# A change to a kernel

A Trainium2 kernel in raw Bass. Each change is traced through the code before it is run; then its result is given, and at the end why.

## The inputs

From the reference program:

~~~python
D_MODEL = 1024
BATCH = 1
SEQ = 256
DEPTH = 2
ATT_HEADS = 4
ATT_HEAD_DIM = 64
ATT_WIDTH = ATT_HEADS * ATT_HEAD_DIM
DILATED_PATTERNS = ((128, 1), (512, 4), (2048, 16))
POOL_WINDOWS = (2, 4, 8, 16)
POOL_GROUP_DIM = 64
POOL_WIDTH = len(POOL_WINDOWS) * POOL_GROUP_DIM
DN_HEADS = 4
DN_HEAD_DIM = 128
DN_WIDTH = DN_HEADS * DN_HEAD_DIM
DN_CONV = 4
DN_CHUNK = 64
MIX_WIDTH = ATT_WIDTH + POOL_WIDTH + DN_WIDTH
IN_SPLITS = (ATT_WIDTH, ATT_WIDTH, ATT_WIDTH, POOL_WIDTH,
             DN_WIDTH, DN_WIDTH, DN_WIDTH, DN_WIDTH, DN_HEADS, DN_HEADS)
IN_WIDTH = sum(IN_SPLITS)
D_FF = 2816
ROPE_THETA = 10000.0
EPS = 1e-6
kernel_name = "hybrid_dilated_pool_deltanet_macaron"
_drawn_inputs = setup_inputs
def setup_inputs(seed: int = 0) -> dict:
    key = jax.random.key(seed)
    ks = jax.random.split(key, 24)
    nrm = lambda kk, shape, fan_in: jax.random.normal(kk, shape, jnp.float32) * (fan_in ** -0.5)
    gain = lambda kk, shape: 1.0 + 0.05 * jax.random.normal(kk, shape, jnp.float32)
    L = DEPTH
    x = jax.random.normal(ks[0], (BATCH, SEQ, D_MODEL), jnp.float32)
    positions = jnp.broadcast_to(jnp.arange(SEQ, dtype=jnp.int32), (BATCH, SEQ))
    dt = jnp.exp(jax.random.uniform(ks[12], (L, DN_HEADS), jnp.float32,
                                    math.log(1e-3), math.log(1e-1)))
    dt_bias = dt + jnp.log(-jnp.expm1(-dt))
    a_log = jnp.log(jax.random.uniform(ks[11], (L, DN_HEADS), jnp.float32, 1.0, 16.0))
    return {
        "x": x,
        "positions": positions,
        "ffn1_norm": gain(ks[1], (L, D_MODEL)),
        "ffn1_w_gate": nrm(ks[2], (L, D_MODEL, D_FF), D_MODEL),
        "ffn1_w_up": nrm(ks[3], (L, D_MODEL, D_FF), D_MODEL),
        "ffn1_w_down": nrm(ks[4], (L, D_FF, D_MODEL), D_FF),
        "mix_norm": gain(ks[5], (L, D_MODEL)),
        "w_in": nrm(ks[6], (L, D_MODEL, IN_WIDTH), D_MODEL),
        "pool_w": nrm(ks[7], (L, len(POOL_WINDOWS), POOL_GROUP_DIM, POOL_GROUP_DIM), POOL_GROUP_DIM),
        "pool_scale": gain(ks[8], (L, POOL_WIDTH)),
        "dn_conv_w": nrm(ks[9], (L, DN_CONV, 3 * DN_WIDTH), DN_CONV),
        "dn_a_log": a_log,
        "dn_dt_bias": dt_bias,
        "dn_out_norm": gain(ks[13], (L, DN_HEAD_DIM)),
        "w_out": nrm(ks[14], (L, MIX_WIDTH, D_MODEL), MIX_WIDTH),
        "ffn2_norm": gain(ks[15], (L, D_MODEL)),
        "ffn2_w_gate": nrm(ks[16], (L, D_MODEL, D_FF), D_MODEL),
        "ffn2_w_up": nrm(ks[17], (L, D_MODEL, D_FF), D_MODEL),
        "ffn2_w_down": nrm(ks[18], (L, D_FF, D_MODEL), D_FF),
        "final_norm": gain(ks[19], (D_MODEL,)),
    }
def setup_inputs(seed=0):
    import zlib
    import numpy as np
    out = dict(_drawn_inputs(seed))
    spreads = {}
    factors = {}
    for name, (base, spread) in spreads.items():
        noise = np.random.default_rng([zlib.crc32(name.encode()), seed]).standard_normal(out[name].shape)
        drawn = base * np.exp(spread * noise) if base else spread * noise
        out[name] = jnp.asarray(drawn.astype(out[name].dtype))
    for name, factor in factors.items():
        out[name] = (out[name] * factor).astype(out[name].dtype)
    return out
~~~

## The kernel

This version passes the check below. Parts that the changes do not touch are left out, as marked.

~~~python
import math
from contextlib import ExitStack
import numpy as np
import concourse.bass as bass
from concourse import mybir
F32 = mybir.dt.float32
F32R = mybir.dt.float32r
I32 = mybir.dt.int32
ALU = mybir.AluOpType
ACT = mybir.ActivationFunctionType
AX = mybir.AxisListType
P = 128
D_MODEL = 1024
SEQ = 256
DEPTH = 2
D_FF = 2816
EPS = 1e-6
HALVES = SEQ // P
KT = D_MODEL // P
# ... lines 20 to 25 left out
    layer, n = layer + n // 3, n % 3
# ... lines 27 to 41 left out
SLOTS = 6
# ... lines 43 to 48 left out
WITH_GATES = P + 4
# ... lines 50 to 53 left out
LAYER_PIECES = 2 * FFN_PIECES + MIX_PIECES
NEWTON_ENTRIES = 12 * DEPTH
# ... lines 56 to 60 left out
SLOT_USES = [2 * SLOT_USES_FFN + n for n in SLOT_USES_MIX]
# ... lines 62 to 115 left out
        at = C_POOL + g * (SEQ + P)
# ... lines 117 to 123 left out
    def __init__(self, sem, per_layer, start=0):
        self.sem, self.per_layer, self.start = sem, per_layer, start
    def at(self, layer, n):
        return self.sem, layer * self.per_layer + n + self.start
def build(nc, x, positions, ffn1_norm, ffn1_w_gate, ffn1_w_up, ffn1_w_down, mix_norm, w_in, pool_w,
# ... lines 129 to 131 left out
    with ctx:
        def sb(name, shape, dt=F32):
            return ctx.enter_context(nc.sbuf_tensor(name, shape, dt))
        def signal(name, per_layer=0, start=0):
            return Signal(ctx.enter_context(nc.semaphore(name)), per_layer, start)
        cst = sb("cst", [P, C_END])
        xr = sb("xr", [P, HALVES, D_MODEL])
        X = sb("X", [P, KT, 2, SEQ], F32R)
        Xh, Xl = X[:, :, 0, :], X[:, :, 1, :]
        raw = sb("raw", [P, SLOTS, D_MODEL])
        Wh = sb("Wh", [P, SLOTS, KT * WITH_GATES], F32R)
# ... lines 143 to 148 left out
        stat = sb("stat", [P, HALVES, 8])
# ... lines 150 to 172 left out
        big = sb("big", [P, HALVES, D_MODEL])
# ... lines 174 to 190 left out
        pooled = sb("pooled", [P, 2, SEQ])
        rB = pooled[:, 0, :]
        pw = sb("pw", [P, DEPTH, 2, POOL_DIM])
        pwl = sb("pwl", [P, 2, POOL_DIM])
        mx = sb("mx", [P, ATT_HEADS, 2])
        sm = sb("sm", [P, ATT_HEADS, 2])
        rc = sb("rc", [P, ATT_HEADS, 2])
        ost = sb("ost", [P, HALVES, 8, DN_HEADS])
        ga = sb("ga", [P, 20, 16])
        nrm_first = hid[0:DEPTH * KT, 1, 0:P]
        nrm_rest = hid[2 * DEPTH * KT:4 * DEPTH * KT, 1, 0:P]
        O, Vn = grow, LT
        g_hi, g_lo = ga[:, 9, 8:16].bitcast(F32R), ga[:, 10, 8:16].bitcast(F32R)
        grow_parts = [X0[:, 2 * i:2 * i + 2, :, :].rearrange("p k a (u t) -> p (k a u) t", t=P) for i in range(2)]
        def weights_of(h):
            return (pr[:, 0, :], pr[:, 1, :], qkr[:, 1, 0:3 * P], VT[:, 0:2, :].rearrange("p a t -> p (a t)")[:, 0:3 * P])[h]
        norm_w = VT[:, :, :].rearrange("p h t -> p (h t)")
        low = dec[:, :, :].rearrange("p (g a b) t -> p g a (b t)", g=2, a=2)
        Dsq = qkr[:, 0, :]
        R1, QS = Dm[:, 0:4, :], Dm[:, 4:8, :]
        Yf = PM
        def with_gates(t):
            a, b = (MIX_SLOTS[i] for i in GATE_PIECES)
            return t[:, a:b + 1:b - a, :].rearrange("p s (k c) -> p s k c", k=KT)
        gates_of = gate_raw[:, :, :, :].rearrange("p l k (s e) -> p l s k e", s=2)
        squares = [t[:, :, :].rearrange("p a t -> p (a t)") for t in (gact, hid)]
        bank = [ctx.enter_context(nc.psum_tensor(f"bank{i}", [P, NW], F32)) for i in range(8)]
        acc = [[bank[0], bank[1]], [bank[2], bank[3]]]
        gbank, ubank = [bank[4], bank[6]], [bank[5], bank[7]]
        xbank = ([bank[0], bank[6], bank[1], bank[2]], [bank[4], bank[5], bank[6], bank[7]],
                 [bank[0], bank[6], bank[1], bank[2]])
        rbank = (bank[0], bank[3], bank[0])
        def xt(n, k):
            return xbank[n][k // 2][:, (k % 2) * SEQ:(k % 2 + 1) * SEQ]
        ident = cst[:, C_IDENT:C_IDENT + P]
        tri = cst[:, C_TRI:C_TRI + P]
        neg = cst[:, C_NEG:C_NEG + P]
        ones = cst[:, C_ONES:C_ONES + P]
        att_mask = cst[:, C_ATT:C_ATT + 3 * P]
        ident_made = signal("ident_made")
# ... lines 231 to 237 stand in the diff
        prm_copied = signal("prm_copied")
        norm_first_in = signal("norm_first_in")
        norms_in = signal("norms_in")
        norms_turned = signal("norms_turned")
        pos_in = signal("pos_in")
        trig_step = signal("trig_step")
        out_dve = signal("out_dve")
        out_act = signal("out_act")
        root_dve = signal("root_dve")
        out_written = signal("out_written")
        landed = [signal(f"landed{s}", 16 * SLOT_USES[s]) for s in range(SLOTS)]
        hi_cast = signal("hi_cast", LAYER_PIECES)
        lo_cast = signal("lo_cast", LAYER_PIECES, SLOTS)
        out_used = signal("out_used", OUT_PIECES)
        norm_w_in = signal("norm_w_in")
        x_new = signal("x_new", 12)
        ss_done = signal("ss_done", 12)
        var_done = signal("var_done", 6)
        ln_done = signal("ln_done", 6)
        rs_done = signal("rs_done", 6)
        newton = signal("newton", 12)
        diag_done = signal("diag_done", 6)
        weighed = signal("weighed")
        turned = signal("turned", 12)
        xh_done = signal("xh_done", 24)
        xl_done = signal("xl_done", 24)
        rb_ps = signal("rb_ps", 3)
        rb_done = signal("rb_done", 3)
        rcol_done = signal("rcol_done", 2)
        xs_raw = signal("xs_raw", 8)
        xs_hi = signal("xs_hi", 4)
        xs_lo = signal("xs_lo", 4)
        gate_scaled = signal("gate_scaled", 2 * TILES)
        silu_scaled = signal("silu_scaled", 2 * TILES)
        gates_done = signal("gates_done", 2 * TILES, 2)
        ups_done = signal("ups_done", 2 * TILES, 2)
        downs_done = signal("downs_done", 2 * TILES, 2)
        silu_done = signal("silu_done", 2 * TILES, 2)
        mul_done = signal("mul_done", 2 * TILES, 2)
        ah_done = signal("ah_done", 2 * TILES, 2)
# ... lines 278 to 380 left out
        def cols(ap, layer, first, width=P):
            return ap[layer, :, bass.ds(first, width)].rearrange("(k p) c -> p k c", p=P)
        def piece(t, s):
            return t[:, s, 0:D_MODEL].rearrange("p (k c) -> p k c", k=KT)
        def mix_piece(t, i):
            if i in GATE_PIECES:
                return t[:, MIX_SLOTS[i], :].rearrange("p (k c) -> p k c", k=KT)[:, :, 0:P]
            return t[:, MIX_SLOTS[i], 0:D_MODEL]
        block = ctx.enter_context(nc.Block())
        @block.sync
        def _(sp):
            for c in range(HALVES):
                sp.dma_start(xr[:, c, :], x[0, c * P:(c + 1) * P, :]).then_inc(x_in[c].sem, 16)
            def load(layer, index, s, src, dst):
                sp.wait_ge(*lo_cast.at(layer, index - SLOTS + 1))
                sp.dma_start(dst, src).then_inc(landed[s].sem, 16)
            def load_tile(layer, f, t, par, first=False):
# ... lines 398 to 400 left out
                load(layer, t * 3 + base, s, cols(gate, layer, t * P), piece(raw, s))
                load(layer, t * 3 + (base + 1), s + 1, cols(up, layer, t * P), piece(raw, s + 1))
                load(layer, t * 3 + (base + (4 if first else 2)), s + 2, down[layer, bass.ds(t * P, P), :], raw[:, s + 2, :])
            def load_ffn(layer, f):
                if f == 1:
                    gate, up, down = FFN[f]
                    for s in (3, 4, 0, 1, 5, 2):
# ... lines 408 to 411 left out
                        sp.dma_start(raw[:, s, :] if j == 2 else piece(raw, s), src).then_inc(landed[s].sem, 16)
# ... lines 413 to 420 left out
            for layer in range(DEPTH):
                load_ffn(layer, 0)
                for i in range(MIX_PIECES):
# ... lines 424 to 426 left out
                    if i < FIRST_OUT:
# ... lines 428 to 431 left out
                        src, dst = cols(w_in, layer, first), piece(raw, s)
                    else:
                        k = OUT_ORDER[i - FIRST_OUT]
                        src, dst = w_out[layer, k * P:(k + 1) * P, :], raw[:, s, :]
                    sp.dma_start(dst, src).then_inc(landed[s].sem, 16)
# ... lines 437 to 443 left out
        def _(pool):
# ... lines 445 to 453 left out
            def trig_tables(pause):
# ... lines 455 to 474 left out
                for i, quarter in enumerate((0.0, 0.5)):
                    h = slice(i * SEQ // 2, (i + 1) * SEQ // 2)
                    step(nc.gpsimd.tensor_scalar(turns[:, h], both[:, h], 1.0 / np.pi, quarter, ALU.mult, ALU.add))
                step(nc.gpsimd.tensor_scalar(turns, turns, rounder, None, ALU.add))
                step(nc.gpsimd.tensor_scalar(turns, turns, -rounder, None, ALU.add))
                for part in parts:
                    step(nc.gpsimd.tensor_scalar(tmp, turns, -part, None, ALU.mult))
                    step(nc.gpsimd.tensor_tensor(both, both, tmp, ALU.add))
                step(nc.gpsimd.tensor_scalar(both[:, SEQ // 2:], both[:, SEQ // 2:], np.pi / 2, None, ALU.add))
                step(nc.gpsimd.tensor_scalar(tmp, turns, 0.5, rounder, ALU.mult, ALU.add))
                step(nc.gpsimd.tensor_scalar(tmp, tmp, -rounder, -2.0, ALU.add, ALU.mult))
                step(nc.gpsimd.tensor_tensor(turns, turns, tmp, ALU.add))
                step(nc.gpsimd.tensor_tensor(turns, turns, turns, ALU.mult))
                step(nc.gpsimd.tensor_scalar(turns, turns, -2.0, 1.0, ALU.mult, ALU.add))
                step(nc.gpsimd.tensor_tensor(square, both, both, ALU.mult))
                series = [(-1.0) ** k / math.factorial(2 * k + 1) for k in range(8)]
                step(nc.gpsimd.tensor_scalar(poly, square, series[7], series[6], ALU.mult, ALU.add))
                for k in range(5, 0, -1):
                    step(nc.gpsimd.tensor_tensor(poly, poly, square, ALU.mult))
                    step(nc.gpsimd.tensor_scalar(poly, poly, series[k], None, ALU.add))
                step(nc.gpsimd.tensor_tensor(poly, poly, square, ALU.mult))
                step(nc.gpsimd.tensor_tensor(poly, poly, both, ALU.mult))
                step(nc.gpsimd.tensor_tensor(poly, poly, both, ALU.add))
                step(nc.gpsimd.tensor_tensor(trig[:, :, :, :].rearrange("p i c e -> p (i c e)"), poly, turns, ALU.mult))
            def scale_tile(layer, T, par):
                pool.wait_ge(*gsum_done.at(layer, T + 1))
                nc.gpsimd.tensor_tensor(gact[:, par, :], gact[:, par, :], rB, ALU.mult).then_inc(gate_scaled.sem, 1)
                pool.wait_ge(*silu_done.at(layer, T + 1))
                nc.gpsimd.tensor_tensor(gact[:, par, :], gact[:, par, :], rB, ALU.mult).then_inc(silu_scaled.sem, 1)
            def load_tables():
                pool.dma_start(cst[:, C_FIRST:], consts[:, :]).then_inc(masks_in.sem, 16)
                for l in range(DEPTH):
                    pool.dma_start(gate_raw[:, l, :, :], cols(w_in, l, IN_WIDTH - GATES, GATES)).then_inc(gate_raw_in.sem, 16)
            def load_small():
                pool.dma_start(dt_all[:, :, :].rearrange("p l h -> p (l h)"),
                               dn_dt_bias.rearrange("l h -> (l h)").partition_broadcast(P)).then_inc(small_in.sem, 16)
                pool.dma_start(al_all[:, :, :].rearrange("p l h -> p (l h)"),
                               dn_a_log.rearrange("l h -> (l h)").partition_broadcast(P)).then_inc(small_in.sem, 16)
                for l in range(DEPTH):
                    for a in range(2):
                        pool.dma_start(pw[a * POOL_DIM:(a + 1) * POOL_DIM, l, :, :],
                                       pool_w[l].rearrange("(j a) c d -> a c j d", a=2)[a]).then_inc(small_in.sem, 16)
            def ffn(layer, f):
                pool.wait_ge(*rb_done.at(layer, 2 * f + 1))
                done = 0
                if layer == 0 and f == 0:
                    tile = [0]
                    def next_tile(step):
                        if step % TRIG_STEPS == 0:
                            scale_tile(layer, tile[0], tile[0] % 2)
                            tile[0] += 1
                    next_tile(0)
                    load_tables()
                    next_tile(0)
                    load_small()
                    trig_tables(next_tile)
                    if tile[0] % 2:
                        next_tile(0)
                    done = tile[0] // 2
                else:
                    scale_tile(layer, 1 + f * TILES, 1)
                    done = 1
# ... lines 537 to 544 stand in the diff
                nc.gpsimd.memset(DT[:, :, 0:HALF], 0.0).then_inc(cleared.sem, 1)
                pool.wait_ge(*gstep.at(layer, 17))
                for to, g in zip(grow_parts, (g_hi, g_lo)):
                    nc.gpsimd.tensor_tensor(to, tri.unsqueeze(1).broadcast_to([P, UNITS, P]),
                                            g.bitcast(F32).unsqueeze(2).broadcast_to([P, UNITS, P]),
                                            ALU.mult).then_inc(tri_g.sem, 1)
                for c in range(HALVES):
                    pool.wait_ge(*lt_raw.at(layer, 2 * c + 2))
                    pool.sem_inc(lt_seen.sem, 1)
                    u = LT[:, 4 * c:4 * c + 4, :]
                    nc.gpsimd.affine_select(out=u, in_=u, compare_op=ALU.not_equal, fill=one, base=0,
                                            pattern=[[0, 4], [-1, P]],
                                            channel_multiplier=1).then_inc(lt_done.sem, 1)
                pool.wait_ge(*v_turned.at(layer, 2))
                for c in range(HALVES):
                    pool.wait_ge(*att_read.at(layer, 2 + c + 1))
                    a8 = big[:, c, 0:512].rearrange("p (h e) -> p h e", e=ATT_DIM)
                    o8 = qkr[:, c, :].rearrange("p (h e) -> p h e", e=ATT_DIM)
                    t8 = rtmp[:, c, :].rearrange("p (h e) -> p h e", e=ATT_DIM)
                    cb = cosd[:, c, :].unsqueeze(1).broadcast_to([P, 8, ATT_DIM])
                    sbd = sind[:, c, :].unsqueeze(1).broadcast_to([P, 8, ATT_DIM])
                    nc.gpsimd.tensor_tensor(o8, a8, cb, ALU.mult).then_inc(rope_cos.sem, 1)
                    nc.gpsimd.tensor_tensor(t8, a8, sbd, ALU.mult).then_inc(rope_sin.sem, 1)
                    pool.wait_ge(*rope_cos.at(layer, c + 1))
                    pool.wait_ge(*rope_sin.at(layer, c + 1))
                    h = ATT_DIM // 2
                    nc.gpsimd.tensor_tensor(o8[:, :, 0:h], o8[:, :, 0:h], t8[:, :, h:],
                                            ALU.subtract).then_inc(roped.sem, 1)
                    nc.gpsimd.tensor_tensor(o8[:, :, h:], o8[:, :, h:], t8[:, :, 0:h],
                                            ALU.add).then_inc(roped.sem, 1)
                ffn(layer, 1)
        @block.tensor
        def _(pe):
            for s, n in ((gates_done, 2), (ups_done, 2), (downs_done, 2)):
                pe.sem_inc(s.sem, n)
            def turn_norms():
                pe.wait_ge(norm_first_in.sem, 16)
                n = DEPTH * KT
                nc.tensor.transpose(bank[7][:, 0:n], nrm_first, cst[0:n, C_IDENT:C_IDENT + n]).then_inc(norms_turned.sem, 1)
            def turn_params():
                pe.wait_ge(rows_in.sem, 16 * 3)
# ... lines 586 to 596 left out
            def column_piece(outp, s):
                for k in range(KT):
                    m = three(outp, piece(Wh, s)[:, k, :], piece(Wl, s)[:, k, :], Xh[:, k, :], Xl[:, k, :],
                              k == 0, k == KT - 1)
                return m
            def wide_piece(b, s, layer, index):
                pe.wait_ge(*hi_cast.at(layer, index + 1))
                for k in range(KT):
                    nc.tensor.matmul(b[:, :], piece(Wh, s)[:, k, :], X[:, k, :, :], start=k == 0, stop=False)
# ... lines 606 to 627 left out
            def first_pair(layer, f, between):
                n, T, base = 2 * f, f * TILES, FFN_BASE[f]
                def wide(b, s, blocks, wait=False):
                    pe.wait_ge(*hi_cast.at(layer, base + s + 1))
                    for j in blocks:
# ... lines 633 to 635 left out
                        nc.tensor.matmul(b[:, :], piece(Wh, s)[:, k, :], X[:, k, :, :], start=j == 0, stop=False,
# ... lines 637 to 686 left out
            def att_part(layer, j, ks, ready=None):
# ... lines 688 to 695 left out
                for i in ks:
# ... lines 697 to 700 left out
                    m = three(b, xh[:, k, t], xl[:, k, t], Wh[:, pair, w], Wl[:, pair, w], i == 0, i == KT - 1)
# ... lines 702 to 735 left out
            def down_quarter(par, c, n, first=False, last=False):
                s = 3 * par + 2
                return three(acc[c][n][:, :], aH[:, par, c * P:(c + 1) * P], aL[:, par, c * P:(c + 1) * P],
                             Wh[:, s, n * NW:(n + 1) * NW], Wl[:, s, n * NW:(n + 1) * NW], first, last)
# ... lines 740 to 756 left out
            def ffn(layer, f):
# ... lines 758 to 780 left out
                def quarter(j, c, n):
# ... lines 782 to 786 left out
                    nc.tensor.matmul(acc[c][n][:, :], aH[:, 1, t], Wh[:, 5, q], start=False, stop=False)
                    nc.tensor.matmul(acc[c][n][:, :], aH[:, 1, t], Wl[:, 5, q], start=False, stop=False)
                    pe.wait_ge(*low_part.at(layer, i))
                    return nc.tensor.matmul(acc[c][n][:, :], aL[:, 1, t], Wh[:, 5, q], start=False, stop=True)
                last_two(quarter_order(*after), ready, quarter, downs_done,
                         (lambda: turn_left(*after)) if after != (DEPTH, 0) else None)
            def mixer(layer):
# ... lines 794 to 797 left out
                def first_piece():
                    s, out = MIX_SLOTS[POS_QK], bank[0][:, 0:SEQ]
                    pe.wait_ge(*hi_cast.at(layer, MIX_BASE + POS_QK + 1))
                    for p in range(KT // 2):
                        pe.wait_ge(*xs_lo.at(layer, p + 1))
                        for k in (2 * p, 2 * p + 1):
                            nc.tensor.matmul(out, piece(Wh, s)[:, k, :], Xh[:, k, :], start=k == 0, stop=False)
                            nc.tensor.matmul(out, piece(Wh, s)[:, k, :], Xl[:, k, :], start=False, stop=False)
# ... lines 806 to 875 left out
                def z_third(ks):
                    s = MIX_SLOTS[POS_Z + 2]
                    for k in ks:
                        m = three(bank[2][:, 0:SEQ], piece(Wh, s)[:, k, :], piece(Wl, s)[:, k, :], Xh[:, k, :], Xl[:, k, :],
# ... lines 880 to 902 left out
                def z_part(ks):
# ... lines 904 to 906 left out
                    for k in ks:
                        m = three(bank[3][:, 0:SEQ], piece(Wh, s)[:, k, :], piece(Wl, s)[:, k, :], Xh[:, k, :], Xl[:, k, :],
# ... lines 909 to 911 left out
                def att_late(j, ks):
# ... lines 913 to 917 left out
                    for k in ks:
                        w = slice(k * P, (k + 1) * P)
                        m = three(out, Xh[:, k, t], Xl[:, k, t], Wh[:, pair, w], Wl[:, pair, w], k == 0, k == KT - 1)
# ... lines 921 to 1041 left out
                def out_quarter(pos, c, n):
                    s, k = MIX_SLOTS[FIRST_OUT + pos], OUT_ORDER[pos]
                    return three(acc[c][n][:, :], Xh[:, k, c * P:(c + 1) * P], Xl[:, k, c * P:(c + 1) * P],
                                 Wh[:, s, n * NW:(n + 1) * NW], Wl[:, s, n * NW:(n + 1) * NW],
# ... lines 1046 to 1138 left out
        def landed_use(layer, f, t_use, s):
            before = 0 if f == 0 else SLOT_USES_FFN + SLOT_USES_MIX[s]
            return landed[s].sem, layer * landed[s].per_layer + (t_use * 16) + 16 * (before + 1)
# ... lines 1142 to 1151 left out
                return att_in, ATT_EARLY + 2
            return out_used, q - FIRST_OUT + 1
        def last_out_use(layer, s):
            return out_used.at(layer, max(k for k in range(OUT_PIECES) if MIX_SLOTS[FIRST_OUT + k] == s) + 1)
        @block.scalar
        def _(act):
            def hi(s):
                return nc.scalar.activation(Wh[:, s, 0:D_MODEL], raw[:, s, :], ACT.Copy).then_inc(hi_cast.sem, 1)
            def hi_mix(layer, i):
                s = MIX_SLOTS[i]
                act.wait_ge(landed[s].sem, layer * landed[s].per_layer
                            + 16 * (SLOT_USES_FFN + MIX_SLOTS[:i].count(s) + 1))
                sig, n = mix_free(i)
                act.wait_ge(*sig.at(layer, n))
                if i in GATE_PIECES:
                    nc.scalar.activation(mix_piece(Wh, i), piece(raw, s), ACT.Copy).then_inc(hi_cast.sem, 1)
                else:
                    hi(s)
            def hi_first(layer, f, s):
                act.wait_ge(*landed_use(layer, f, 0, s))
                if f == 0:
                    tile, part = divmod(s, 3)
                    act.wait_ge(*(gates_done, ups_done, downs_done)[part].at(layer, tile - 1))
                else:
                    act.wait_ge(*last_out_use(layer, s))
                hi(s)
            def x_ready(layer, n, c, b):
                if layer == 0 and n == 0:
                    act.wait_ge(x_in[c].sem, 16)
                else:
                    act.wait_ge(*x_new.at(layer, 4 * n + quarter_no(layer, n, c, b)))
            def inverse(layer, n, c):
                act.wait_ge(*var_done.at(layer, 2 * n + c + 1))
                nc.scalar.activation(stat[:, c, 3:4], stat[:, c, 2:3], ACT.Ln).then_inc(ln_done.sem, 1)
                act.wait_ge(*ln_done.at(layer, 2 * n + c + 1))
                nc.scalar.activation(stat[:, c, 4:5], stat[:, c, 3:4], ACT.Exp, scale=-0.5).then_inc(rs_done.sem, 1)
            def norm_final():
                for c in range(HALVES):
                    for b in range(2):
                        act.wait_ge(*x_new.at(DEPTH, 2 * c + b + 1))
                        if c == 1:
                            act.wait_ge(*ss_done.at(DEPTH, b + 1))
                        nc.scalar.activation(squares[b], xr[:, c, b * NW:(b + 1) * NW], ACT.Square, scale=D_MODEL ** -0.5,
                                             accum_out=stat[:, c, b:b + 1]).then_inc(ss_done.sem, 1)
                    act.wait_ge(newton.sem, NEWTON_ENTRIES + 3 * c + 1)
                    act.wait_ge(*ss_done.at(DEPTH, 2 * c + 2))
                    nc.scalar.activation(stat[:, c, 3:4], stat[:, c, 1:2], ACT.Ln, bias=stat[:, c, 5:6]).then_inc(ln_done.sem, 1)
                    act.wait_ge(*ln_done.at(DEPTH, c + 1))
                    nc.scalar.activation(stat[:, c, 4:5], stat[:, c, 3:4], ACT.Exp, scale=-0.5).then_inc(rs_done.sem, 1)
                act.wait_ge(root_dve.sem, 2)
                act.wait_ge(weighed.sem, 1)
                nc.scalar.activation(big[:, 1, 0:NW], big[:, 1, 0:NW], ACT.Copy, scale=stat[:, 1, 7:8]).then_inc(out_act.sem, 1)
                act.wait_ge(out_act.sem, 1)
                act.dma_start(out[0, P:SEQ, 0:NW], big[:, 1, 0:NW]).then_inc(out_written.sem, 16)
            def enter(layer, n, fourth_cast=None):
                first = layer == 0 and n == 0
                def square(c, b):
                    x_ready(layer, n, c, b)
                    nc.scalar.activation(big[:, c, b * NW:(b + 1) * NW], xr[:, c, b * NW:(b + 1) * NW], ACT.Square,
                                         scale=D_MODEL ** -0.5, accum_out=stat[:, c, b:b + 1]).then_inc(ss_done.sem, 1)
                def split(j):
                    k = SPLIT_ORDER[j]
                    if j % 4 >= 2:
                        act.wait_ge(*xl_done.at(layer, 8 * n + j - 1))
                    nc.scalar.activation((X0h if n == 1 else Xh)[:, k, :], xt(n, k), ACT.Copy,
                                         scale=nrm_all[:, n, layer, k:k + 1]).then_inc(xh_done.sem, 1)
                if first:
                    for c, b in ROW_ORDER[0:2]:
                        square(c, b)
                    act.wait_ge(zeroed.sem, 2)
# ... lines 1222 to 1228 stand in the diff
                    act.wait_ge(*turned.at(layer, 4 * n + 2))
                    for j in range(4):
                        split(j)
                    if fourth_cast is not None:
                        fourth_cast()
                    else:
                        square(*TURN_ORDER[2])
                act.wait_ge(*turned.at(layer, 4 * n + 4))
# ... lines 1237 to 1245 stand in the diff
                    if fourth_cast is not None:
                        square(*TURN_ORDER[2])
                    square(1, 1)
                for c in range(HALVES):
# ... lines 1250 to 1255 stand in the diff
                act.wait_ge(*gates_done.at(layer, T + 1))
                act.wait_ge(*gsum_done.at(layer, T - 1))
                nc.scalar.activation(low[:, 0, par, :], gbank[par][:, SEQ:], ACT.Copy).then_inc(glow_done.sem, 1)
            def silu(layer, f, t, par):
                T = t + f * TILES
                act.wait_ge(*gate_scaled.at(layer, T + 1))
                nc.scalar.activation(gact[:, par, :], gact[:, par, :], ACT.Silu).then_inc(silu_done.sem, 1)
            def up_low(layer, f, t, par):
                T = t + f * TILES
                act.wait_ge(*ups_done.at(layer, T + 1))
                act.wait_ge(*mul_done.at(layer, T - 1))
                nc.scalar.activation(low[:, 1, par, :], ubank[par][:, SEQ:], ACT.Copy).then_inc(ulow_done.sem, 1)
            def hidden_high(layer, f, t, par):
                T = t + f * TILES
                act.wait_ge(*mul_done.at(layer, T + 1))
                act.wait_ge(*downs_done.at(layer, T - 1))
                nc.scalar.activation(aH[:, par, :], hid[:, par, :], ACT.Copy).then_inc(ah_done.sem, 1)
            def first_step(layer, f):
                gate_low(layer, f, 0, 0)
                up_low(layer, f, 0, 0)
                if layer == 0 and f == 0:
                    hi_first(layer, f, 4)
                hi_first(layer, f, 2)
                silu(layer, f, 0, 0)
                hidden_high(layer, f, 0, 0)
                hi_first(layer, f, 5)
            def step(layer, f, t, par, next_use):
                T = t + f * TILES
                s = 3 * (1 - par)
                def cast(j, used):
                    act.wait_ge(*landed_use(layer, f, next_use, s + j))
                    act.wait_ge(*used.at(layer, T))
                    hi(s + j)
                gate_low(layer, f, t, par)
                cast(0, gates_done)
                cast(1, ups_done)
                silu(layer, f, t, par)
                up_low(layer, f, t, par)
                hidden_high(layer, f, t, par)
                cast(2, downs_done)
# ... lines 1296 to 1316 left out
            def mixer(layer):
# ... lines 1318 to 1341 left out
                def copy_half(j):
# ... lines 1343 to 1348 left out
                    if j < ATT_EARLY:
                        act.wait_ge(*rcol_done.at(layer, c + 1))
                        act.wait_ge(*ss_done.at(layer, 8))
                        if width > P:
                            nc.scalar.activation(ga[:, 0, c * GATES:(c + 1) * GATES].rearrange("p (s e) -> p s e", s=2),
                                                 src[:, :, P:], ACT.Copy, scale=stat[:, c, 7:8]).then_inc(gates_in.sem, 1)
                        op = nc.scalar.activation(to, src[:, :, 0:P], ACT.Copy, scale=stat[:, c, 7:8])
# ... lines 1356 to 1368 left out
                nc.scalar.activation(with_gates(Wh)[:, :, :, P:], gates_of[:, layer, :, :, :], ACT.Copy).then_inc(gate_hi.sem, 1)
# ... lines 1370 to 1542 left out
            def next_casts(layer):
                def cast(j):
                    if layer < DEPTH - 1:
                        hi_first(layer + 1, 0, j)
                return cast
            for layer in range(DEPTH):
# ... lines 1549 to 1552 left out
                for j in (0, 1, 3, 4):
                    hi_first(layer, 1, j)
# ... lines 1555 to 1558 left out
        def _(dve):
            def lo(s):
                return nc.vector.tensor_tensor(Wl[:, s, 0:D_MODEL], raw[:, s, :], Wh[:, s, 0:D_MODEL].bitcast(F32),
                                               ALU.subtract).then_inc(lo_cast.sem, 1)
            def lo_piece(layer, index, s):
                dve.wait_ge(*hi_cast.at(layer, index + 1))
                lo(s)
            def lo_mix(layer, i):
                if i in GATE_PIECES:
                    dve.wait_ge(*hi_cast.at(layer, MIX_BASE + i + 1))
                    nc.vector.tensor_tensor(mix_piece(Wl, i), piece(raw, MIX_SLOTS[i]), mix_piece(Wh, i).bitcast(F32),
# ... lines 1570 to 1572 left out
            def lo_gates(layer):
                dve.wait_ge(*gate_hi.at(layer, 1))
                nc.vector.tensor_tensor(with_gates(Wl)[:, :, :, P:], gates_of[:, layer, :, :, :],
                                        with_gates(Wh)[:, :, :, P:].bitcast(F32), ALU.subtract).then_inc(gate_lo.sem, 1)
            def variance(layer, n, c):
                st = [stat[:, c, i:i + 1] for i in range(8)]
                dve.wait_ge(*ss_done.at(layer, 4 * n + quarter_no(layer, n, c, 1)))
                nc.vector.tensor_scalar(st[2], st[0], st[1], EPS, ALU.add, ALU.add).then_inc(var_done.sem, 1)
            def refine(layer, n, c):
                st = [stat[:, c, i:i + 1] for i in range(8)]
                dve.wait_ge(*rs_done.at(layer, 2 * n + c + 1))
                nc.vector.scalar_tensor_tensor(st[5], st[2], st[4], st[4], ALU.mult, ALU.mult).then_inc(newton.sem, 1)
                dve.wait_ge(*newton.at(layer, 2 * (2 * n + c) + 1))
                nc.vector.tensor_scalar(st[6], st[5], -0.5, 1.5, ALU.mult, ALU.add).then_inc(newton.sem, 1)
                dve.wait_ge(*newton.at(layer, 2 * (2 * n + c) + 2))
                return st[6], st[4]
            def enter(layer, n, update_quarter=None):
# ... lines 1590 to 1595 left out
                def root(c):
                    a, b = refine(layer, n, c)
                    if n == 1:
                        nc.vector.tensor_tensor(stat[:, c, 7:8], a, b, ALU.mult).then_inc(rcol_done.sem, 1)
# ... lines 1600 to 1641 left out
            def gate_sum(layer, f, t, par):
# ... lines 1643 to 1645 left out
                nc.vector.tensor_tensor(gact[:, par, :], gbank[par][:, 0:SEQ], low[:, 0, par, :],
                                        ALU.add).then_inc(gsum_done.sem, 1)
            def up_sum(layer, f, t, par):
# ... lines 1649 to 1652 left out
                nc.vector.tensor_tensor(hid[:, par, :], ubank[par][:, 0:SEQ], low[:, 1, par, :],
                                        ALU.add).then_inc(usum_done.sem, 1)
# ... lines 1655 to 1694 left out
            def step(layer, f, t, par):
                s = 3 * (1 - par)
                def cast(j):
                    dve.wait_ge(*hi_cast.at(layer, t * 3 + (FFN_BASE[f] + 3 + j + 1)))
# ... lines 1699 to 1706 left out
            def last_step(layer, f, follow):
                T = (f + 1) * TILES
                left, right = slice(0, P), slice(P, SEQ)
                def sum_half(t):
                    return nc.vector.tensor_tensor(hid[:, 1, t], ubank[1][:, t], low[:, 1, 1, t], ALU.add)
# ... lines 1712 to 1752 left out
            def update(layer, part, scale, done):
                def quarter(c, b):
# ... lines 1755 to 1759 left out
                    nc.vector.scalar_tensor_tensor(r, acc[c][b][:, :], scale, r, ALU.mult, ALU.add).then_inc(x_new.sem, 1)
                return quarter
            def mixer(layer):
                def conv_rest(i):
# ... lines 1764 to 1766 left out
                    for back in range(1, TAPS):
                        col = R_CONV + (TAPS - 1 - back) * 3 * DN_HEADS + tap_row(i)
                        op = nc.vector.scalar_tensor_tensor(dst[:, back:], src[:, 0:SEQ - back], prm[:, col:col + 1],
                                                            dst[:, back:], ALU.mult, ALU.add)
# ... lines 1771 to 1814 left out
                small(nc.vector.tensor_tensor(row(1), gin[:, :, 4:8], per_head(14), ALU.add))
# ... lines 1816 to 1820 left out
                small(nc.vector.tensor_scalar(row(4), e, 1.0, None, ALU.add))
                small(nc.vector.tensor_scalar(row(6), gex[:, :, 0:4], 1.0, None, ALU.add))
                small(nc.vector.reciprocal(ga[:, 7, 0:8], ga[:, 6, 0:8]))
                small(nc.vector.tensor_scalar(row(8), row(4), -1.0, 1e-30, ALU.add, ALU.max))
                small(nc.vector.reciprocal(ga[:, 10, 0:8], ga[:, 8, 0:8]))
                small(nc.vector.tensor_tensor(row(11), row(10), e, ALU.mult))
                small(nc.vector.tensor_scalar(row(12), e, -0.5, 1.0, ALU.mult, ALU.add))
# ... lines 1828 to 1831 left out
                small(nc.vector.scalar_tensor_tensor(ga[:, 1, 0:8], ga[:, 1, 0:8], 0.0, ga[:, 11, 0:8], ALU.max, ALU.add))
# ... lines 1833 to 1837 left out
                for c in range(HALVES):
                    dve.wait_ge(*k_squared.at(layer, c + 1))
                    small(nc.vector.tensor_reduce(k_sum[:, 4 * c:4 * c + 4], k_squares[c].rearrange("p (u d) -> p u d", u=4),
                                                  AX.X, ALU.add))
                small(nc.vector.tensor_scalar(k_sq, k_sum, EPS, None, ALU.add))
# ... lines 1843 to 1848 left out
                small(nc.vector.tensor_scalar(q_eps, ga[:, 13, 8:16], EPS, EPS / DN_SCALE ** 2, ALU.add, ALU.mult))
# ... lines 1850 to 1852 left out
                for c in range(HALVES):
                    dve.wait_ge(*cum_row.at(layer, c + 1))
                    for h in range(DN_HEADS):
                        u = 4 * c + h
                        op = nc.vector.scalar_tensor_tensor(dec[:, u, :], bank[2 + c][:, h * P:(h + 1) * P], gc[:, u:u + 1],
                                                            neg, ALU.subtract, ALU.add)
# ... lines 1859 to 1933 left out
                def mask_scores(h):
                    dve.wait_ge(*scored.at(layer, h + 1))
                    nc.vector.scalar_tensor_tensor(weights_of(h), bank[h % 2][:, 0:3 * P], ATT_SCALE, att_mask, ALU.mult,
                                                   ALU.add).then_inc(masked.sem, 1)
# ... lines 1938 to 1949 left out
                def out_variance(c):
                    dve.wait_ge(*o_sq.at(layer, c + 1))
                    nc.vector.tensor_reduce(ost[:, c, 0, :], Dsq.rearrange("p (u d) -> p u d", u=4), AX.X,
                                            ALU.add).then_inc(o_ss.sem, 1)
                    dve.wait_ge(*o_ss.at(layer, c + 1))
                    nc.vector.scalar_tensor_tensor(ost[:, c, 1, :], ost[:, c, 0, :], 1.0 / P, q_eps[:, 4 * c:4 * c + 4], ALU.mult,
                                                   ALU.add).then_inc(o_var.sem, 1)
                def out_norm(c):
# ... lines 1958 to 1963 left out
                    nc.vector.tensor_scalar(s[6], s[5], -0.5, 1.5, ALU.mult, ALU.add).then_inc(o_newton.sem, 1)
# ... lines 1965 to 1981 left out
                for h in range(DN_HEADS):
                    op = nc.vector.scalar_tensor_tensor(R1[:, h, :], bank[5][:, h * P:(h + 1) * P], neg_e[:, 4 + h:5 + h],
                                                        V[:, 4 + h, :], ALU.mult, ALU.add)
# ... lines 1985 to 2000 left out
                nc.vector.tensor_tensor(O[:, 4:8, :], bank[6][:, :].rearrange("p (u d) -> p u d", u=4), QS,
                                        ALU.add).then_inc(o_done.sem, 1)
# ... lines 2003 to 2009 left out
                dve.wait_ge(*att_hi.at(layer, 1))
                nc.vector.tensor_tensor(Xl[:, 0, :], bank[4][:, 0:SEQ], Xh[:, 0, :].bitcast(F32),
                                        ALU.subtract).then_inc(att_lo.sem, 1)
                lo_mix(layer, 28)
                dve.wait_ge(*att_hi.at(layer, 2))
                nc.vector.tensor_tensor(Xl[:, 1, :], bank[5][:, 0:SEQ], Xh[:, 1, :].bitcast(F32),
                                        ALU.subtract).then_inc(att_lo.sem, 1)
                for c in range(HALVES):
                    u = slice(4 * c, 4 * c + 4)
                    dve.wait_ge(*o_turned.at(layer, c + 1))
                    nc.vector.scalar_tensor_tensor(Yf[:, u, :], bank[6 + c][:, :].rearrange("p (u d) -> p u d", u=4),
                                                   prm[:, R_ONORM:R_ONORM + 1], SZ[:, :, c * P:(c + 1) * P],
                                                   ALU.mult, ALU.mult).then_inc(y_gated.sem, 1)
                lo_mix(layer, 29)
                for c in range(HALVES):
                    dve.wait_ge(*y_hi.at(layer, c + 1))
                    nc.vector.tensor_tensor(Xl[:, 4:8, c * P:(c + 1) * P], Yf[:, 4 * c:4 * c + 4, :],
                                            Xh[:, 4:8, c * P:(c + 1) * P].bitcast(F32), ALU.subtract).then_inc(y_lo.sem, 1)
                lo_mix(layer, 30)
                lo_mix(layer, 31)
            for s, n in ((lo_cast, SLOTS), (silu_done, 2), (mul_done, 2), (ah_done, 2), (al_done, 2), (gsum_done, 2)):
                dve.sem_inc(s.sem, n)
            dve.sem_inc(x_new.sem, 4)
            nc.vector.memset(bias[:, 0:1], EPS).then_inc(zeroed.sem, 1)
            dve.wait_ge(zeroed.sem, 1)
            dve.wait_ge(ident_made.sem, 4)
            def mixer_casts(layer):
                return lambda j: lo_mix(layer, j)
            def next_casts(layer):
                def cast(j):
                    if layer < DEPTH - 1:
                        lo_piece(layer + 1, j, j)
                return cast
            for layer in range(DEPTH):
                enter(layer, 0, None if layer == 0 else update(layer - 1, 2, 0.5, downs_done.at(layer - 1, 2 * TILES)))
                ffn(layer, 0, mixer_casts(layer))
                enter(layer, 1, update(layer, 0, 0.5, downs_done.at(layer, TILES)))
                mixer(layer)
                enter(layer, 2, update(layer, 1, 1.0, out_used.at(layer, OUT_PIECES)))
                ffn(layer, 1, next_casts(layer))
            last = update(DEPTH - 1, 2, 0.5, downs_done.at(DEPTH - 1, 2 * TILES))
# ... lines 2051 to 2060 stand in the diff
                dve.wait_ge(newton.sem, NEWTON_ENTRIES + 3 * c + 2)
                nc.vector.tensor_scalar(st[6], st[5], -0.5, 1.5, ALU.mult, ALU.add).then_inc(newton.sem, 1)
                dve.wait_ge(newton.sem, NEWTON_ENTRIES + 3 * c + 3)
                nc.vector.tensor_tensor(st[7], st[6], st[4], ALU.mult).then_inc(root_dve.sem, 1)
                dve.wait_ge(root_dve.sem, c + 1)
            def finish(c, b):
                q = slice(b * NW, (b + 1) * NW)
                if c == 1:
                    dve.wait_ge(*x_new.at(DEPTH, 4))
                nc.vector.scalar_tensor_tensor(big[:, c, q], xr[:, c, q], stat[:, c, 7:8], norm_w[:, q], ALU.mult,
                                               ALU.mult).then_inc(out_dve.sem, 1)
            last(0, 0)
# ... lines 2073 to 2085 stand in the diff
_INS = ("x", "positions", "ffn1_norm", "ffn1_w_gate", "ffn1_w_up", "ffn1_w_down", "mix_norm", "w_in", "pool_w",
        "pool_scale", "dn_conv_w", "dn_a_log", "dn_dt_bias", "dn_out_norm", "w_out", "ffn2_norm", "ffn2_w_gate",
        "ffn2_w_up", "ffn2_w_down", "final_norm")
def kernel(**inputs):
    import concourse.bacc as bacc
    from concourse.bass_utils import run_bass_kernel_spmd
    nc = bacc.Bacc("TRN2", target_bir_lowering=False, num_devices=1)
    arrays = {n: np.ascontiguousarray(inputs[n]) for n in _INS}
    arrays["consts"] = constants()
    args = {n: nc.dram_tensor(f"in_{n}", a.shape, mybir.dt.from_np(a.dtype), kind="ExternalInput").ap()
            for n, a in arrays.items()}
    args["out"] = nc.dram_tensor("out_x", (1, SEQ, D_MODEL), F32, kind="ExternalOutput").ap()
    build(nc, **args)
    r = run_bass_kernel_spmd(nc, [{f"in_{n}": a for n, a in arrays.items()}], core_ids=[0])
    return r.results[0]["out_x"]
~~~

## The check

Each version is built for the chip and then run in the instruction-level simulator with its race detector on. The run must end, and the outputs must be finite and agree with the reference within bounds. A version can fail by a data race, a semaphore race, a deadlock, NaN or inf, wrong values, a read of memory that it has not written, or a refusal by the build. The simulator fills memory that was never written with NaN and refuses most reads of bytes that still belong to an earlier tile.

## Change 1, to the kernel above

~~~diff
--- before.py
+++ after.py
@@ -231,7 +231,6 @@
         x_in = [signal(f"x_in{c}") for c in range(HALVES)]
         masks_in = signal("masks_in")
         rows_in = signal("rows_in")
-        up_first = signal("up_first")
         small_in = signal("small_in")
         zeroed = signal("zeroed")
         prm_turned = signal("prm_turned")
@@ -537,8 +536,9 @@
                 with pool.Fori(done, TILES // 2) as g:
                     for par in range(2):
                         scale_tile(layer, g * 2 + (par + f * TILES), par)
-            pool.wait_ge(landed[1].sem, 16)
-            nc.gpsimd.tensor_copy(Wh[:, 1, 0:D_MODEL], raw[:, 1, :]).then_inc(up_first.sem, 1)
+            for i in range(2):
+                pool.wait_ge(landed[i].sem, 16)
+                nc.gpsimd.tensor_copy(Wh[:, i, 0:D_MODEL], raw[:, i, :]).then_inc(hi_cast.sem, 1)
             for layer in range(DEPTH):
                 ffn(layer, 0)
                 pool.wait_ge(*att_in.at(layer, ATT_EARLY))
@@ -1222,7 +1222,6 @@
                     act.wait_ge(*turned.at(layer, 3))
                     for j in range(4):
                         split(j)
-                    hi_first(layer, 0, 0)
                 else:
                     for c, b in TURN_ORDER[0:2]:
                         square(c, b)
@@ -1237,9 +1236,6 @@
                 for j in range(4, 8):
                     split(j)
                 if first:
-                    act.wait_ge(up_first.sem, 1)
-                    act.wait_ge(*hi_cast.at(layer, 1))
-                    act.sem_inc(hi_cast.sem, 1)
                     for c, b in ROW_ORDER[2:4]:
                         square(c, b)
                 else:
@@ -1250,6 +1246,7 @@
                     inverse(layer, n, c)
                 act.preload_act_table_set(SILU)
                 if first:
+                    act.wait_ge(*hi_cast.at(layer, 2))
                     hi_first(layer, 0, 3)
             def gate_low(layer, f, t, par):
                 T = t + f * TILES
@@ -2051,10 +2048,12 @@
             def half_variance(c):
                 dve.wait_ge(*ss_done.at(DEPTH, 2 * c + 1))
                 nc.vector.tensor_scalar(stat[:, c, 5:6], stat[:, c, 0:1], EPS, None, ALU.add).then_inc(newton.sem, 1)
+            def whole_variance(c):
+                dve.wait_ge(*ss_done.at(DEPTH, 2 * c + 2))
+                nc.vector.tensor_scalar(stat[:, c, 2:3], stat[:, c, 0:1], stat[:, c, 1:2], EPS, ALU.add,
+                                        ALU.add).then_inc(var_done.sem, 1)
             def final_root(c):
                 st = [stat[:, c, i:i + 1] for i in range(8)]
-                dve.wait_ge(*ss_done.at(DEPTH, 2 * c + 2))
-                nc.vector.tensor_scalar(st[2], st[0], st[1], EPS, ALU.add, ALU.add).then_inc(var_done.sem, 1)
                 dve.wait_ge(*var_done.at(DEPTH, c + 1))
                 dve.wait_ge(*rs_done.at(DEPTH, c + 1))
                 nc.vector.scalar_tensor_tensor(st[5], st[2], st[4], st[4], ALU.mult, ALU.mult).then_inc(newton.sem, 1)
@@ -2073,13 +2072,15 @@
             last(0, 1)
             half_variance(0)
             last(1, 0)
+            whole_variance(0)
             dve.wait_ge(norm_w_in.sem, 16)
             dve.wait_ge(*x_new.at(DEPTH, 3))
             nc.vector.tensor_tensor(big[:, 1, 0:NW], xr[:, 1, 0:NW], norm_w[:, 0:NW], ALU.mult).then_inc(weighed.sem, 1)
             last(1, 1)
+            half_variance(1)
             final_root(0)
-            half_variance(1)
             finish(0, 0)
+            whole_variance(1)
             final_root(1)
             finish(1, 1)
             finish(0, 1)
~~~

### Trace

1. The diff, hunk by hunk.
- Signal list: `up_first` goes.
- Pool prologue: one copy of slot 1 that incremented `up_first` becomes a loop over slots 0 and 1. Each trip waits on `landed[i]`, copies `raw[:, i, :]` to `Wh[:, i, 0:D_MODEL]` and increments `hi_cast`.
- Scalar `enter`, first branch: `hi_first(layer, 0, 0)` goes.
- Scalar `enter`, after the second splits: the `up_first` wait, the `hi_cast` wait and the `sem_inc` of `hi_cast` go.
- Scalar `enter`, end: a wait on `hi_cast.at(layer, 2)` before `hi_first(layer, 0, 3)`.
- Vector tail: `whole_variance(c)` is split from `final_root(c)`. It writes `stat[:, c, 2]` and increments `var_done`.
- Vector tail order: `whole_variance(0)` after `last(1, 0)`; `half_variance(1)` now before `final_root(0)`; `whole_variance(1)` after `finish(0, 0)`.

2. Operands of the Pool loop. `Wh` is an SBUF tensor of type F32R and `raw` is an F32 SBUF tensor, with 1024 columns on each side. The slot-1 form of this copy is the old line with the index fixed, and slot 0 differs only in the offset. No PSUM is touched, so the GpSimd bar on PSUM is not met. `up_first` had its wait in the deleted scalar lines and its increment in the deleted Pool line; no printed line still names it.

3. Does the `hi_cast` count still fit its readers? Before: the scalar cast of slot 0 gave 1, and the `sem_inc` gave 2 after the Pool copy. Now Pool gives 1 for slot 0 and 2 for slot 1. The next increment is the scalar `hi_first(layer, 0, 3)`, held behind `act.wait_ge(*hi_cast.at(layer, 2))`, whose value is 0 * LAYER_PIECES + 2 + 0 = 2. So 3 can only come after 2. The readers `hi_cast.at(layer, base + s + 1)` with s = 0 and s = 1 wait for 1 and 2.

4. Can the two Pool increments come in the wrong order? Each Q7 core finishes its share of the first copy before it starts the second, and an instruction completes only when all eight are done. The second completion therefore cannot precede the first. A value of 1 means slot 0 is written.

5. Waits lost with the removed `hi_first(layer, 0, 0)`: `landed[0]` at 16, which the Pool loop now has, and `gates_done.at(0, -1)`, value 0 - 1 + 2 = 1, which the tensor queue's initial `sem_inc` of 2 met. This is the first use of slot 0 of `Wh`, so no earlier reader exists. The reload of raw slot 0 waits on `lo_cast`, whose subtraction waits for `hi_cast` at 1, so the DMA stays behind the Pool read.

6. Could the prologue block? Pool waits for `landed[0]` and `landed[1]`, whose loads wait on `lo_cast.at(0, index - 5)`: values 1 and 2, covered by the Vector engine's initial `sem_inc` of 6. Pool lines 445 to 453 are left out, but the old slot-1 wait stood at this same place. No cycle appears.

7. The tail, with N = `NEWTON_ENTRIES` = 24. By the old order the increments of `newton` were:
- `half_variance(0)`: N+1
- `final_root(0)`, product into `st[5]`: N+2
- `final_root(0)`, `st[6]`: N+3
- `half_variance(1)`: N+4
- `final_root(1)`: N+5 and N+6

The constants `3 * c + 1`, `3 * c + 2`, `3 * c + 3` match this order exactly.

8. The new order is `half_variance(0)` N+1, `half_variance(1)` N+2, `final_root(0)` product N+3 and `st[6]` N+4, then `final_root(1)` N+5 and N+6. What does `final_root(0)` now wait for? After
`nc.vector.scalar_tensor_tensor(st[5], st[2], st[4], st[4], ALU.mult, ALU.mult).then_inc(newton.sem, 1)`
comes `dve.wait_ge(newton.sem, NEWTON_ENTRIES + 3 * c + 2)`, which for c = 0 is N+2. `half_variance(1)` meets that value without the product.

9. Then `nc.vector.tensor_scalar(st[6], st[5], -0.5, 1.5, ...)` reads `stat[:, 0, 5]`, which the product just before it on the same queue writes. Does the Vector queue alone order them? The Trainium skill's VectorE page says the pipeline drain does not make a same-engine read-after-write safe, and reports stale reads where no semaphore stands between. The two instructions are adjacent, and the only wait between them is already satisfied.

10. The next wait shifts too. `3 * c + 3` gives N+3, which the product's increment meets, not that of the `st[6]` instruction, which gives N+4. So `nc.vector.tensor_tensor(st[7], st[6], st[4], ALU.mult)` reads `stat[:, 0, 6]` with no wait on its writer. That is a second unordered pair.

11. Does another wait close the pair by chance? Before the product stand `var_done.at(DEPTH, 1)` and `rs_done.at(DEPTH, 1)`; both precede the write of `st[5]` and say nothing of its completion. `root_dve` comes after both reads. Nothing closes it.

12. Is the value at the wait ambiguous instead, which would be a semaphore race? All `newton` increments come from the Vector queue in program order, and each wait is met by a definite increment. The fault lies in which memory access the wait covers.

13. For c = 1 the counts realign: the product gives N+5 and the wait is N+5; `st[6]` gives N+6 and the wait is N+6. The scalar wait at `newton` N+4 for c = 1 now passes after the `st[6]` instruction of c = 0, and `half_variance(1)` at N+2 lies before it, so the Ln bias `stat[:, 1, 5]` is written.

14. Does the reordering hang? `half_variance(1)` waits for `ss_done.at(DEPTH, 3)`, from the scalar square of c = 1, b = 0. That square follows the c = 0 Ln and Exp, which need N+1 and `ss_done` 2, both met earlier, and `x_new.at(DEPTH, 3)`, given by `last(1, 0)`. `whole_variance(0)` needs `ss_done` 2, from squares over `last(0, 0)` and `last(0, 1)`. `whole_variance(1)` needs `ss_done` 4, after `last(1, 1)`. The scalar N+4 comes from `final_root(0)`, ahead of any wait on the c = 1 `rs_done`. No cycle.

15. `var_done` counts: `whole_variance(0)` gives 1 and `whole_variance(1)` gives 2, each ahead of the `final_root` that waits for it. The write of `stat[:, c, 2]` happens once per half, and the only printed reader in the tail is the product.

16. Weighing: the `hi_cast` hand-over holds and the tail does not hang. The moved `half_variance(1)` takes the `newton` value that `final_root(0)` relies on, so `stat[:, 0, 5]` and then `stat[:, 0, 6]` are read with no order after their writers, on every schedule. Stale values could also make the output wrong, but the race detector should meet the unordered pair first. The forecast is a data race on `stat` in `final_root(0)`.

Verdict before the run: it fails with a data race (chance of passing: 4 in 100).

### Result

The version failed with a data race.

~~~text
RaceCondition: Single-core race (core 0)
READ(stat) without proper synchronization with prior op WRITE(stat) which is DVE instruction #1199, but this READ is only synchronized with DVE instructions through #1198.
Prior Instruction I-8393 : DVE TensorScalarPtr wait:S[rs_done]>=13 out=[dt.float32@stat_set+5:[[16, 128], [1, 1]]] in=[dt.float32@stat_set+2:[[16, 128], [1, 1]], dt.float32@stat_set+4:[[16, 128], [1, 1]], dt.float32@stat_set+4:[[16, 128], [1, 1]]] op0=AluOpType.mult reverse0=False op1=AluOpType.mult reverse1=False apply_transpose=False is_tensor_scalar_addr=False is_scalar_tensor_tensor=True is_tensor_tensor_scan=False negate_second_output=False  update:S[newton]++1
Current Instruction I-8395 : DVE TensorScalarPtr wait:S[newton]>=26 out=[dt.float32@stat_set+6:[[16, 128], [1, 1]]] in=[dt.float32@stat_set+5:[[16, 128], [1, 1]], -0.5, 1.5] op0=AluOpType.mult reverse0=False op1=AluOpType.add reverse1=False apply_transpose=False is_tensor_scalar_addr=False is_scalar_tensor_tensor=False is_tensor_tensor_scan=False negate_second_output=False  update:S[newton]++1
~~~

## Trying a fix

Steps 8 to 10 found this: `newton` >= 26 in I-8395 is N+2, given by the moved `half_variance(1)`, not by I-8393, whose product is #1199. The two `final_root` waits must name N+3, N+4 for c = 0 and N+5, N+6 for c = 1; the new order can stay.

~~~diff
--- before.py
+++ after.py
@@ -2058,7 +2058,7 @@
                 dve.wait_ge(*rs_done.at(DEPTH, c + 1))
                 nc.vector.scalar_tensor_tensor(st[5], st[2], st[4], st[4], ALU.mult, ALU.mult).then_inc(newton.sem, 1)
-                dve.wait_ge(newton.sem, NEWTON_ENTRIES + 3 * c + 2)
+                dve.wait_ge(newton.sem, NEWTON_ENTRIES + 2 * c + 3)
                 nc.vector.tensor_scalar(st[6], st[5], -0.5, 1.5, ALU.mult, ALU.add).then_inc(newton.sem, 1)
-                dve.wait_ge(newton.sem, NEWTON_ENTRIES + 3 * c + 3)
+                dve.wait_ge(newton.sem, NEWTON_ENTRIES + 2 * c + 4)
                 nc.vector.tensor_tensor(st[7], st[6], st[4], ALU.mult).then_inc(root_dve.sem, 1)
                 dve.wait_ge(root_dve.sem, c + 1)
~~~

Both waits now count the increment of the instruction whose result is read next, for each half. The scalar wait at N+4 for c = 1 still covers `half_variance(1)` at N+2, and the N+5 increment follows `rs_done` of that half, so no uncounted increment races it. No wait asks for a count beyond what the queue has already issued. A fault later in the tail may have been hidden, but the printed waits there hold. Chance of passing: 92 in 100.

The patched version passed the check.

The run confirms the two wait constants together, not one by one; the patched version was not run on a chip. It cures the fault and keeps the new order and the `hi_cast` hand-over. What it leaves is the scalar wait, N+4 for c = 1: `half_variance(1)` gives N+2, so by the printed lines `NEWTON_ENTRIES + c + 1` would suffice. "No wait asks for a count beyond what the queue has already issued" holds only for the Vector queue's own waits on `newton`: when the scalar queue reaches its N+4 wait, `final_root(0)` may not have issued that increment.

## Why change 1 failed

The deciding rule, a completion wait for a same-engine read-after-write, is on the Trainium skill's VectorE page, which measured stale reads on trn2 when no semaphore stood between two consecutive instructions. A chip would thus be exposed too (this kernel was not run there). Before the change `half_variance(1)` stood after `final_root(0)`, so each wait there was met by the instruction whose result is read next.

The trace in hindsight. The forecast was right. Step 8 decided it, and step 9 names the reported pair.

The second unordered pair, in step 10, is not in the message; the patched version waits there for N+4, so it does not have it.

Steps 3, 5 and 6 rest partly on left-out lines: `FFN_BASE`, the first loads and the first low casts. The patched version keeps the `hi_cast` hand-over and the new tail order, so its pass in the simulator closes those doubts and the hang asked about in step 14.

To carry over. When an instruction that increments a counting semaphore is moved past others that do, recount the value each increment gives and compare it with every wait constant, including waits between two adjacent instructions of one VectorE queue.
